# A change to a kernel

A Trainium2 kernel in raw Bass. Each change is traced through the code before it is run; then its result is given, and at the end why.

## The inputs

From the reference program:

~~~python
D_MODEL = 1024
BATCH = 1
SEQ = 256
DEPTH = 4
N_MIXERS = 3
HEAD_DIM = 64
N_HEADS = 12
MIX_WIDTH = N_HEADS * HEAD_DIM
N_MEM = 256
N_MEM_HEADS = 4
MEM_WIDTH = N_MEM_HEADS * HEAD_DIM
ROPE_DIM = HEAD_DIM // 4
ROPE_THETA = 500000.0
POS_OFFSET_RANGE = 8192
IDX_HEADS = 8
IDX_DIM = 64
TOPK_MAX = 256
QBLOCK_A = 64
DIL_PAIRS = ((128, 1), (512, 4), (2048, 16))
B_GROUP_HEADS = 4
B_V_DIM = MIX_WIDTH // B_GROUP_HEADS
MOBA_BLOCK = 256
MOBA_TOPK = 3
QBLOCK_C = 16
D_FF = -(-8 * D_MODEL // (3 * 256)) * 256
ALPHA = (2 * DEPTH) ** 0.25
BETA = (8 * DEPTH) ** -0.25
LN_EPS = 1e-5
WIDTH_A = 3 * MIX_WIDTH + IDX_HEADS * IDX_DIM + IDX_HEADS + IDX_DIM + MEM_WIDTH
WIDTH_BC = 3 * MIX_WIDTH + MEM_WIDTH
DEPTH_2 = 2
RW_HEADS = 8
RW_HEAD = 64
RW_DIM = RW_HEADS * RW_HEAD
RW_LORA_W = 64
RW_LORA_A = 64
RW_LORA_G = 128
RW_SPLITS = [RW_DIM, 2 * RW_DIM, 3 * RW_DIM, 3 * RW_DIM + RW_LORA_W,
             3 * RW_DIM + RW_LORA_W + RW_LORA_A]
SG_GROUPS = 4
SG_CHUNK = 128
def setup_inputs(seed=0):
    out = dict(first_inputs(seed))
    for name, value in second_inputs(seed + 1).items():
        if name != "x":
            out[name + "_2"] = value
    return out
def setup_inputs(seed=0):
    import zlib
    import numpy as np
    out = dict(_drawn_inputs(seed))
    spreads = {}
    factors = {'mem_ln_g': 8.0,
     'mem_ln_b': 5.239,
     'idx_kn_g': 6.04,
     'idx_kn_b': 8.0,
     'rw_w2_2': 8.0,
     'rw_a0_2': 2.786,
     'rw_k_k_2': 6.945,
     'rw_k_a_2': 4.851,
     'rw_gn_g_2': 8.0,
     'rw_gn_b_2': 8.0,
     'sg_ln_g_2': 8.0,
     'sg_ln_b_2': 8.0,
     'mla_q_norm_2': 8.0,
     'mla_kv_norm_2': 8.0,
     'moe_b_group_2': 8.0,
     'moe_b_expert_2': 8.0}
    for name, (base, spread) in spreads.items():
        noise = np.random.default_rng([zlib.crc32(name.encode()), seed]).standard_normal(out[name].shape)
        drawn = base * np.exp(spread * noise) if base else spread * noise
        out[name] = jnp.asarray(drawn.astype(out[name].dtype))
    for name, factor in factors.items():
        out[name] = (out[name] * factor).astype(out[name].dtype)
    return out
~~~

## The kernel

This version passes the check below. Parts that the changes do not touch are left out, as marked.

~~~python
import math
from contextlib import ExitStack, contextmanager
import numpy as np
import concourse.bass as bass
from concourse import mybir
ALU = mybir.AluOpType
ACT = mybir.ActivationFunctionType
AX = mybir.AxisListType
F32 = mybir.dt.float32
I32 = mybir.dt.int32
U32 = mybir.dt.uint32
P = 128
D = 1024
SEQ = 256
NT = SEQ // P
KD = D // P
# ... lines 17 to 44 left out
XA_HEADS = 4
GROUPS, PER_GROUP = 4, 8
EXPERTS = GROUPS * PER_GROUP
MOE_FF = 512
TOGETHER = 4
ROUNDS = EXPERTS // TOGETHER
PIECES = 6 * TOGETHER
PLACES = P // TOGETHER
COLUMNS = EXPERTS
# ... lines 54 to 76 stand in the diff
        earlier.append(taken.get(s))
        taken[s] = m
    for n, s in enumerate(oldest):
        assert taken[s] <= count - RING + n
    return places, earlier
FFN_UNITS = D_FF // (2 * P)
FFN_HELD = 6
FIRST_LAYERS = DEPTH
SECOND_LAYERS = DEPTH_2
ROOTS = NT * (1 + 2 * FIRST_LAYERS + len(range(0, FIRST_LAYERS, 3)) + 3 * SECOND_LAYERS
              + 3 * len(range(0, SECOND_LAYERS, 2)) + len(range(1, SECOND_LAYERS, 2)))
ROOTS_FIRST = NT * (1 + 2 * FIRST_LAYERS + len(range(0, FIRST_LAYERS, 3)))
ROOTS_MIXER = NT * 3
LAYER_NORMS = 1 + 2 * FIRST_LAYERS + 3 * SECOND_LAYERS
# ... lines 91 to 109 left out
    lo = ROUTER_CONST + CONST_AT[name][0] - CONST_AT["numbers"][0]
    return slice(lo, lo + CONST_AT[name][1])
def mixer_const(name):
    lo = CONST_AT[name][0] - CONST_AT["rw_masks"][0]
# ... lines 114 to 117 left out
        at, n = CONST_AT[name]
# ... lines 119 to 150 left out
    def __init__(self, sem, ahead=0):
        self.sem = sem
        self.n = -ahead
        self.turn = None
    def skip(self, k=1):
        self.n += k
    def next(self, k=1):
        self.n += k
        return self.value()
# ... lines 160 to 181 left out
def build(nc, A, out):
    ctx = ExitStack()
    with ctx:
        def sem(name):
            return ctx.enter_context(nc.semaphore(name))
        def psum(name, banks):
            return ctx.enter_context(nc.psum_tensor(name, [P, banks, 512], F32))
        ring = ctx.enter_context(nc.sbuf_tensor("ring", [P, RING, SLOT], F32))
        x = ctx.enter_context(nc.sbuf_tensor("x", [P, NT, D], F32))
        ident = ctx.enter_context(nc.sbuf_tensor("ident", [P, P], F32))
        causal = ctx.enter_context(nc.sbuf_tensor("causal", [P, NT, SEQ], F32))
        small = ctx.enter_context(nc.sbuf_tensor("small", [P, 128], F32))
# ... lines 194 to 199 left out
        def at(offset, *dims):
            n = math.prod(dims)
            assert offset + n <= ARENA, (offset, dims)
            v = arena[:, offset:offset + n]
            if len(dims) == 1:
                return v
            names = "abcde"[:len(dims)]
            return v.rearrange(f"p ({' '.join(names)}) -> p {' '.join(names)}",
                               **dict(zip(names, dims)))
        xT = at(0, KD, SEQ)
        mixT = at(2048, KD, SEQ)
        memT = at(4096, KD, SEQ)
        PROJ = 6144
# ... lines 213 to 286 left out
        PAIR = GATE + 768
        rowsT = at(PAIR, KD, P)
# ... lines 289 to 295 left out
        moe_sum = at(2048, NT, D)
        moe_x = at(PAIR + 4352, NT, 2, 4, P)
# ... lines 298 to 303 stand in the diff
        rwT = [at(RW, 4, 4, P), spare[:, 0, :].rearrange("p (a j s) -> p a j s", a=4, j=4)]
        rw_G = at(RW + 2048, NT, RW_HEADS, 4, RW_CHUNK)
# ... lines 306 to 335 left out
        latentT = at(2304, 4, SEQ)
        xa_v = at(PROJ, NT, D)
# ... lines 338 to 344 stand in the diff
        bn = small[:, 32:56].rearrange("p (t f) -> p t f", t=NT)
        mean_var = small[:, 56:60].rearrange("p (t f) -> p t f", t=NT)
# ... lines 347 to 355 left out
        angle = small[:, 96:112].rearrange("p (t f) -> p t f", t=NT)
        turns = small[:, 112:128].rearrange("p (t f) -> p t f", t=NT)
# ... lines 358 to 364 stand in the diff
        tr_full, tr_done = sem("tr_full"), sem("tr_done")
        ln_done = sem("ln_done")
# ... lines 367 to 381 left out
        first_products, first_copied = sem("first_products"), sem("first_copied")
        middle_products, unit_complete, unit_silu_done = sem("middle_products"), sem("unit_complete"), sem("unit_silu_done")
# ... lines 384 to 390 stand in the diff
        early_memory_done = sem("early_memory_done")
        rest_loaded = [sem(f"rest_loaded{n}") for n in range(SECOND_LAYERS)]
        rest_gate_up = [sem(f"rest_gate_up{n}") for n in range(SECOND_LAYERS)]
# ... lines 394 to 399 stand in the diff
        act_for_pe, act_for_vec = sem("act_for_pe"), sem("act_for_vec")
# ... lines 401 to 413 left out
        dve_step = sem("dve_step")
        root_asked, root_done = sem("root_asked"), sem("root_done")
# ... lines 416 to 421 stand in the diff
                return spare[:, s - MEMORY_PLACE, :]
            if s == VALUES_PLACE:
                return memT.rearrange("p k q -> p (k q)")
            return ring[:, s, :] if s < RING else extra[:, s - RING, :]
        def values_ahead(layer):
            return layer + 1 < SECOND_LAYERS
# ... lines 428 to 461 left out
        def _(sp):
            free = Tally(slots_used, ahead=RING)
            place = [0]
            def slot():
                if free.due():
                    sp.wait_ge(slots_used, free.value())
# ... lines 468 to 470 left out
            def load(s, lo, hi, src):
# ... lines 472 to 474 left out
                sp.dma_start(dst, src).then_inc(slot_full[s], 16)
# ... lines 476 to 481 left out
            def load_columns(w, c):
                load(slot(), 0, SLOT, w[:, c:c + 256].rearrange("(k p) n -> p k n", p=P))
# ... lines 484 to 486 left out
            def load_rows_out(w, kind):
                def heads(s, place_at, block, count):
                    for e in range(2):
                        first = 384 * (block // 3) + 192 * e + 64 * (block % 3)
                        dst = ring[64 * e:64 * e + 64, s, D * place_at:D * (place_at + count)].rearrange("p (j n) -> p j n", j=count)
                        sp.dma_start(dst, w[first:first + 64 * count, :].rearrange("(j r) n -> r j n", r=64)).then_inc(slot_full[s], 16)
# ... lines 493 to 504 left out
            def rows(v):
# ... lines 506 to 521 left out
            def load_moe(layer):
                s = slot()
                v = ring[:, s, 0:KD * 36].rearrange("p (k n) -> p k n", k=KD)
                for lo, hi, name in ((0, GROUPS, "moe_w_group_2"), (GROUPS, 36, "moe_w_expert_2")):
                    sp.dma_start(v[:, :, lo:hi], A[name][layer].rearrange("(k p) n -> p k n", p=P)).then_inc(slot_full[s], 16)
                load(s, 512, 516, rows(A["moe_b_group_2"][layer]))
                load(s, 516, 548, rows(A["moe_b_expert_2"][layer]))
# ... lines 529 to 541 stand in the diff
                def sources():
                    for i in range(ROUNDS):
                        for part in zip(*[pieces(i * TOGETHER + n, "(p k) n -> p k n") for n in range(TOGETHER)]):
# ... lines 545 to 551 stand in the diff
                        sp.wait_ge(slots_used, before + earlier[m] + 1)
                    elif s < RING:
                        sp.wait_ge(slots_used, before + (s - before) % RING - RING + 1)
# ... lines 555 to 560 stand in the diff
                        sp.wait_ge(logit_full, XA_HEADS * (layer + 1))
                    elif s == VALUES_PLACE and layer:
                        sp.wait_ge(pv_full, 2 * XA_HEADS * (layer + 1))
                    dst = slot_rows(s).rearrange("p (k n) -> p k n", k=src.shape[1])
                    if m < len(slots) - TOGETHER:
                        sp.dma_start(dst, src).then_inc(slot_full[s], 16)
                    else:
                        sp.dma_start(dst[:, :, 0:512], src[:, :, 0:512]).then_inc(first_half_loaded, 16)
                        last_halves.append((s, dst[:, :, 512:D], src[:, :, 512:D]))
                for s, dst, src in last_halves:
                    sp.dma_start(dst, src).then_inc(slot_full[s], 16)
                free.skip(len(slots))
                place[0] += len(slots)
                sp.wait_ge(overflow_known, layer + 1)
                overflow = sp.value_load(ints[0:1, 16 + layer:17 + layer], min_val=0, max_val=1)
                t_added = Tally(rest_added[layer])
                with sp.If(overflow):
# ... lines 578 to 584 stand in the diff
            def const(name):
                a, n = CONST_AT[name]
                return A["consts"][:, a:a + n]
            sp.dma_start(ident[:, :], const("ident")).then_inc(x_loaded, 16)
            sp.dma_start(x[:, 0, :], A["x"][0, 0:P, :]).then_inc(x_loaded, 16)
            sp.dma_start(x[:, 1, :], A["x"][0, P:2 * P, :]).then_inc(second_tile_loaded, 16)
            load_chunk(A["w_in_a"][0], *FIRST_CHUNKS[0][0])
            sp.dma_start(memrows, A["mem"][0].rearrange("(t p) d -> p t d", p=P)).then_inc(input_loaded, 16)
            sp.dma_start(causal[:, :, :].rearrange("p t k -> p (t k)"), const("causal")).then_inc(input_loaded, 16)
            sp.dma_start(inv_freq, const("inv_freq")).then_inc(input_loaded, 16)
            sp.dma_start(ints[:, 0:NT].bitcast(I32), A["positions"]).then_inc(input_loaded, 16)
# ... lines 596 to 618 left out
            for layer in range(SECOND_LAYERS):
                j = layer // 2
                if layer % 2 == 0:
# ... lines 622 to 631 left out
                    sp.dma_start(ring[0:64, s, 0:512], A["rw_w2_2"][j]).then_inc(slot_full[s], 16)
                    sp.dma_start(ring[64:128, s, 0:512], A["rw_a2_2"][j]).then_inc(slot_full[s], 16)
# ... lines 634 to 641 left out
                    load_chunk(w_in, *AB_LORA, per=KD)
# ... lines 643 to 648 left out
                    load(s, 0, 512, rows(A["rw_gn_g_2"][j]))
                    load(s, 512, 1024, rows(A["rw_gn_b_2"][j]))
                    for k in (512, 0):
                        for c in (0, 512):
# ... lines 653 to 659 stand in the diff
                    lo = CONST_AT["rope2_cos"][0]
                    load(s, 512, 576, A["consts"][:, lo:lo + 64])
# ... lines 662 to 668 left out
                if layer == 0:
                    load_linear(A["xa_wkv_2"][layer])
                else:
                    load_columns(A["xa_wkv_2"][layer], D)
                load_linear(A["xa_wq_2"][layer])
                load_linear(A["xa_wo_2"][layer])
# ... lines 675 to 681 stand in the diff
                sp.dma_start(out[0, t * P:(t + 1) * P, lo:hi], x[:, t, lo:hi]).then_inc(out_written, 16)
            sp.wait_ge(out_written, 16 * 3)
        @block.tensor
        def _(pe):
            full = [Tally(s) for s in slot_full]
            place = [0]
            t_proj = Tally(proj_done, ahead=2)
# ... lines 689 to 707 left out
            def slot(loads=1):
                s = place[0] % RING
                place[0] += 1
                pe.wait_ge(slot_full[s], full[s].next(16 * loads))
# ... lines 712 to 715 left out
            def mm(o, lhsT, rhs, start=True, stop=True, one_group=True):
                return nc.tensor.matmul(o, lhsT, rhs, start=start, stop=stop, skip_group_check=not one_group)
# ... lines 718 to 738 left out
            def output_products(kind, stored, behind_first, xT_free, loads=(1, 1, 1, 1), free_slots=0, bank_read=None):
                rows = []
# ... lines 741 to 743 left out
                def part(u, n):
# ... lines 745 to 913 left out
            def attend_pairs(pairs, between=None, behind_logits=None, banks_free=None, behind_turns=None):
                base, count = pairs_done[0], len(pairs)
                pairs_done[0] += count
                def logits(i):
                    j = base + i
                    parts, _, causal_pair = pairs[i]
# ... lines 920 to 942 left out
                def values(i):
                    j = base + i
                    _, v, causal_pair = pairs[i]
# ... lines 946 to 1018 left out
            def ffn(second_tile=None):
# ... lines 1020 to 1079 left out
                rows = {}
                def part(u, n):
# ... lines 1082 to 1136 left out
            def mixer_ab():
# ... lines 1138 to 1213 left out
                def products_of_rows(t, u):
# ... lines 1215 to 1217 left out
                    for i in range(2):
                        for j in range(2):
                            for o in range(2):
                                for e in range(2):
                                    rows = rwT[t][parts[o], 2 * u + i, :, parts[e]]
                                    last = mm(lin[parts[e], 2 * u + o, 256 * i + 128 * j:256 * i + 128 * j + 128], rows[:, 2 + j, :], rows[:, 0:2, :])
                    last.then_inc(gm_full, 1)
                    for i in range(2):
                        for o in range(2):
                            for e in range(2):
                                rows = rwT[t][parts[o], 2 * u + i, :, parts[e]]
# ... lines 1229 to 1414 left out
            def memory_attention(layer):
# ... lines 1416 to 1429 left out
                def first_scores():
                    pe.wait_ge(proj_done, t_proj.n + 1)
# ... lines 1432 to 1435 left out
                for h in range(0, XA_HEADS, 2):
                    for n in range(2):
                        cross_turn(h + n)
                    if h == 0:
                        pe.wait_ge(proj_done, t_proj.n + 2)
# ... lines 1441 to 1445 left out
            def memory_keys(o, w):
                for blk in range(2):
                    for k in range(KD):
                        last = mm(o[:, blk * SEQ:(blk + 1) * SEQ], w[:, k, blk * P:(blk + 1) * P], second_memT[:, k, :],
                                  start=k == 0, stop=k == KD - 1)
                return last
            def memory_values(o, w):
                for t in range(NT):
                    for k in range(KD):
                        yield mm(o[:, t * SEQ:(t + 1) * SEQ], second_memT[:, k, t * P:(t + 1) * P], w[:, k, :],
                                 start=k == 0, stop=k == KD - 1)
            def half_bank():
                pair = 2 * (lin_items[0] % 2)
                lin_items[0] += 1
                if t_proj.due():
                    pe.wait_ge(proj_done, t_proj.value())
# ... lines 1462 to 1473 left out
            def moe(layer):
# ... lines 1475 to 1477 left out
                def values(n):
                    for _ in range(n):
                        next(values_left, None)
                w = ring[:, s, 0:KD * 36].rearrange("p (k n) -> p k n", k=KD)
                for t in range(NT):
# ... lines 1483 to 1486 left out
                    o = sco[:, t, 0:36]
# ... lines 1488 to 1494 stand in the diff
                pe.wait_ge(vec_for_pe, t_vec.next())
# ... lines 1496 to 1506 left out
                slots, _ = expert_slots(place[0], layer)
                place[0] += len(slots)
# ... lines 1509 to 1525 stand in the diff
                        s = next(next_slot)
                        pe.wait_ge(slot_full[s], full[s].next(16))
                        parts.append(slot_rows(s).rearrange("p (k n) -> p k n", k=k))
                    return parts
                def gather(half):
                    for k in range(4):
                        for t in range(NT):
                            last = mm(trp[:, banks[half], k * P:(k + 1) * P], moe_x[:, t, half, k, :], gathering[:, t, :],
                                      start=t == 0, stop=t == NT - 1)
                    last.then_inc(tr_full, 1)
                def last_outputs():
                    last_slots = [next(next_slot) for _ in range(TOGETHER)]
                    for n in range(2):
                        if n == 0:
                            pe.wait_ge(first_half_loaded, 16 * TOGETHER * (layer + 1))
                        else:
                            for s in last_slots:
                                pe.wait_ge(slot_full[s], full[s].next(16))
# ... lines 1544 to 1568 left out
                pe.wait_ge(x_ordered, layer + 1)
                pe.wait_ge(selected, t_selected.next())
                t_y.skip(NT)
                for i in range(ROUNDS):
# ... lines 1573 to 1597 left out
                    if i == 1 and values_ahead(layer):
                        pe.wait_ge(early_memory_done, len(EARLY_MEMORY))
# ... lines 1600 to 1608 left out
                    elif values_ahead(layer):
                        pe.wait_ge(proj_done, t_proj.n + 2)
                    pe.wait_ge(tr_done, t_columns.next())
                    for half in range(2):
# ... lines 1613 to 1625 left out
                        if half == 0:
                            pe.wait_ge(tr_done, t_columns.next())
                            if i + 1 < ROUNDS:
# ... lines 1629 to 1634 left out
                tr_items[0] += 4 * ROUNDS
                t_tr.skip(4 * ROUNDS)
                pe.wait_ge(pair_out, t_out.next())
# ... lines 1638 to 1650 stand in the diff
                        pe.wait_ge(rest_added[layer], t_added.next())
                        for f in range(4):
# ... lines 1653 to 1667 left out
            for layer in range(FIRST_LAYERS):
# ... lines 1669 to 1700 left out
                def memory_heads_inside():
                    next(scores_left)
                    yield
                    pe.wait_ge(proj_done, memory_ready)
                    memory_heads()
                    yield
                def heads_inside():
# ... lines 1708 to 1712 left out
                    pe.wait_ge(proj_done, memory_ready)
# ... lines 1714 to 1824 left out
        def _(act):
            used = Tally(slots_used)
# ... lines 1827 to 1861 left out
            def attend_pairs(kinds, between=None):
                base, count = pairs_done[0], len(kinds)
# ... lines 1864 to 1939 left out
            def mixer_ab():
# ... lines 1941 to 1954 left out
                def shift(which):
                    lo, n = AB_MIXED[which]
                    dst = shifted[which]
                    act.wait_ge(proj_done, proj_items[0])
# ... lines 1959 to 1975 left out
                def exponents(t):
# ... lines 1977 to 1982 left out
                    nc.scalar.activation(rw_decay[:, t, :, :].rearrange("p a b -> p (a b)"), sco[:, t, 0:8], ACT.Exp).then_inc(act_for_vec, 1)
                def shift_values(t):
                    lo, n = AB_VALUES
                    act.wait_ge(proj_done, proj_items[0])
# ... lines 1987 to 2006 left out
                for level in range(1, 6):
                    for t in range(NT):
                        act.wait_ge(t1_full, NT * (level - 1) + t + 1)
                        nc.scalar.activation(rw_T1[:, t, :, :].rearrange("p h k -> p (h k)"), lin[:, t, :], ACT.Copy).then_inc(t1_done, 1)
                for t in range(NT):
                    act.wait_ge(z_full, t + 1)
                    nc.scalar.activation(rw_Z[:, t, :], sco[:, t, :], ACT.Copy).then_inc(z_done, 1)
                def correction(t, e):
                    rs = slice(64 * e, 64 * e + 64)
                    act.wait_ge(sa_full, 2 * t + e + 1)
                    nc.scalar.activation(rw_SA[rs, :, :], lin[rs, 0:2, 256 * t:256 * t + 256], ACT.Copy, scale=-1.0).then_inc(sa_done, 1)
                correction(0, 0)
                act.wait_ge(wt_full, 1)
                for t in range(NT):
                    nc.scalar.activation(rw_WT[:, t, :].rearrange("p (a e s) -> p e a s", a=4, e=2),
                                         sco[:, :, 256 * t:256 * t + 256].rearrange("p e (a s) -> p e a s", a=4), ACT.Copy).then_inc(wt_done, 1)
                for t, e in ((0, 1), (1, 0), (1, 1)):
# ... lines 2024 to 2026 left out
                    nc.scalar.activation(rw_rS[rs, t, :].rearrange("p (a o d) -> p o a d", o=2, d=64),
                                         sco[rs, :, 256 * t:256 * t + 256].rearrange("p o (a d) -> p o a d", a=4), ACT.Copy).then_inc(rs_done, 1)
# ... lines 2029 to 2032 left out
            def evacuate_columns(dst, chunks, scale=1.0):
                for c in chunks:
                    act.wait_ge(slots_used, used.next(2))
# ... lines 2036 to 2038 left out
                    nc.scalar.activation(dst[:, 4 * c:4 * c + 4, :].rearrange("p a b -> p (a b)"),
                                         lin[:, pair:pair + 2, :].rearrange("p a b -> p (a b)"), ACT.Copy, scale=scale).then_inc(proj_done, 1)
            def evacuate_half(dst):
                act.wait_ge(slots_used, used.next())
                pair = 2 * (lin_items[0] % 2)
                lin_items[0] += 1
                proj_items[0] += 1
                nc.scalar.activation(dst, lin[:, pair, :].rearrange("p (a b) -> p a b", a=2), ACT.Copy).then_inc(proj_done, 1)
            def mla():
                def evacuate_full(dst, scale=1.0):
# ... lines 2049 to 2052 left out
                    src = lin[:, pair:pair + 2, :]
                    if dst.shape[1] == 4:
# ... lines 2055 to 2061 stand in the diff
                evacuate_full(mla_qr)
                for b in range(0, 16, 4):
# ... lines 2064 to 2066 left out
                used.skip(2 + 2)
# ... lines 2068 to 2092 left out
            def moe(layer):
# ... lines 2094 to 2096 left out
                last.then_inc(x_ordered, 1)
# ... lines 2098 to 2105 left out
                def gathered():
                    for half in range(2):
                        act.wait_ge(tr_full, t_tr.next())
                        nc.scalar.activation(rowsT[:, 4 * half:4 * half + 4, :].rearrange("p a b -> p (a b)"), trp[:, banks[half], :],
                                             ACT.Copy).then_inc(tr_done, 1)
                gathered()
                if values_ahead(layer):
                    even_lin()
                    used.skip(1)
                    lin_items[0] += 1
# ... lines 2116 to 2128 stand in the diff
                    act.wait_ge(tr_full, t_tr.next())
                    nc.scalar.activation(spreadT.rearrange("p a b -> p (a b)"), trp[:, banks[1], 0:NT * P], ACT.Copy).then_inc(tr_done, 1)
                    if i + 1 < ROUNDS:
                        gathered()
                    if i == ROUNDS - 1:
                        act.wait_ge(lin_full, t_lin.next())
                        nc.scalar.activation(pair_y[:, 0:512], lin[:, 0, :], ACT.Copy).then_inc(pair_out, 1)
                        act.wait_ge(slots_used, used.next(2 * TOGETHER))
                        nc.scalar.activation(pair_y[:, 512:D], lin[:, 1, :], ACT.Copy).then_inc(pair_out, 1)
                        break
                    act.wait_ge(slots_used, used.next(2 * TOGETHER))
                    nc.scalar.activation(pair_y, lin[:, 0:2, :].rearrange("p a b -> p (a b)"), ACT.Copy).then_inc(pair_out, 1)
                    if i == 0:
                        act.wait_ge(overflow_known, layer + 1)
                        overflow = act.value_load(ints[0:1, 16 + layer:17 + layer], min_val=0, max_val=1)
# ... lines 2144 to 2149 stand in the diff
                            nc.scalar.activation(rest_silu_g, sco[:, 0, 0:SEQ], ACT.Silu).then_inc(rest_silu[layer], 1)
            columns(xT)
# ... lines 2152 to 2225 left out
            for layer in range(SECOND_LAYERS):
# ... lines 2227 to 2230 left out
                used.skip(4 + 1)
                tile_columns(xT, 0)
                if layer == 0:
                    used.skip(1)
                    columns(second_memT)
                tile_columns(xT, 1)
                memory_attention(layer)
                used.skip(4 + 1)
# ... lines 2239 to 2245 stand in the diff
                    used.skip(1)
        @block.gpsimd
        def _(pool):
# ... lines 2249 to 2254 left out
            def find_roots(count, n):
# ... lines 2256 to 2274 left out
            def make_rows(matrix, sums):
# ... lines 2276 to 2280 left out
                nc.gpsimd.tensor_tensor(fourth, w21, second, ALU.subtract).then_inc(rows_made, 1)
            def make_heads(quarter, sums):
# ... lines 2283 to 2287 left out
                nc.gpsimd.tensor_tensor(fourth, h12, second, ALU.subtract).then_inc(heads_made, 1)
            def projection_sums(kind):
                slots, stored, xT_free = projection_slots.pop(0)
                for u, (s, loaded) in enumerate(slots):
                    pool.wait_ge(slot_full[s], loaded)
# ... lines 2293 to 2317 left out
        def _(dve):
            used = Tally(slots_used)
# ... lines 2320 to 2343 left out
            def own_slot(loads):
                s = place[0] % RING
                passed(1, loads)
                dve.wait_ge(slot_full[s], ring_fill[s])
# ... lines 2348 to 2360 left out
            def normalise(rows, t, s, dst=None):
                dst = rows if dst is None else dst
                for h in range(2):
                    last = V.bn_stats(bn[:, t, h * 6:h * 6 + 6], rows[:, t, h * 512:(h + 1) * 512])
                last.then_inc(dve_step, 1)
                dve.wait_ge(dve_step, t_step.next())
                scaled(rows, t, s, dst)
            def scaled(rows, t, s, dst=None):
                dst = rows if dst is None else dst
# ... lines 2370 to 2376 stand in the diff
                                       ALU.mult, ALU.add).then_inc(ln_done, 1)
            def add_and_normalise(alpha):
                complete = used.n
# ... lines 2380 to 2448 left out
            def attend_pairs(masks, blocks, between=None):
                base, count = pairs_done[0], len(masks)
# ... lines 2451 to 2911 left out
            def route(layer):
# ... lines 2913 to 2924 left out
                for t in range(NT):
# ... lines 2926 to 2937 left out
                    V.tensor_tensor(router[:, t, 10:11], top8[:, t, 1:2], top8[:, t, 0:1], ALU.subtract).then_inc(vec_for_act, 1)
# ... lines 2939 to 2978 left out
            def moe(layer):
# ... lines 2980 to 3002 left out
                    V.tensor_scalar(moe_sum[:, t, :], x[:, t, :], ALPHA_2, None, ALU.mult).then_inc(y_added, 1)
# ... lines 3004 to 3010 stand in the diff
                    used.skip(2 * TOGETHER)
# ... lines 3012 to 3016 left out
                    if i + 1 < ROUNDS:
# ... lines 3018 to 3036 left out
                with dve.If(overflow):
# ... lines 3038 to 3041 left out
                    with rounds(dve, EXPERTS, {t_rest_silu: 4, t_output: 1, t_added: 1}) as i:
                        for f in range(4):
                            dve.wait_ge(rest_silu[layer], t_rest_silu.next())
                            V.tensor_tensor(rest_hT[:, f, :], rest_silu_g, sco[:, 0, SEQ:2 * SEQ], ALU.mult).then_inc(rest_hidden[layer], 1)
# ... lines 3046 to 3056 left out
                for t in (1, 0):
# ... lines 3058 to 3060 left out
                    V.bn_aggr(mean_var[:, t, :], bn[:, t, :]).then_inc(dve_step, 1)
# ... lines 3062 to 3067 left out
                def centred(t):
                    V.scalar_tensor_tensor(x[:, t, :], moe_sum[:, t, :], mean_var[:, t, 0:1], ring[:, s, 0:D],
                                           ALU.subtract, ALU.mult).then_inc(dve_step, 1)
# ... lines 3071 to 3103 left out
            whole = [rope_tmp[:, 0, 0:16], rope_tmp[:, 0, 16:32]]
            V.tensor_scalar(whole[0], small[:, 96:112], 1 / (2 * math.pi), 0.25, ALU.mult, ALU.add).then_inc(dve_step, 1)
# ... lines 3106 to 3228 left out
~~~

## The check

Each version is built for the chip and then run in the instruction-level simulator with its race detector on. The run must end, and the outputs must be finite and agree with the reference within bounds. A version can fail by a data race, a semaphore race, a deadlock, NaN or inf, wrong values, a read of memory that it has not written, or a refusal by the build. The simulator fills memory that was never written with NaN and refuses most reads of bytes that still belong to an earlier tile.

## Change 1, to the kernel above

~~~diff
--- before.py
+++ after.py
@@ -54,23 +54,26 @@
 RING = 12
 SLOT = 2048
 EXPERT_EXTRA = 6
-VALUES_PLACE, MEMORY_PLACE, KEYS_PLACE, X_PLACE = [RING + EXPERT_EXTRA + n for n in range(4)]
-EARLY_MEMORY = (256, 768, D + 256, D + 768)
+VALUES_PLACE, MEMORY_PLACE, KEYS_PLACE, X_PLACE, COLUMNS_PLACE = [RING + EXPERT_EXTRA + n for n in range(5)]
+EARLY_MEMORY = (0, D + 512)
 def expert_slots(first, layer):
     oldest = [(first + s) % RING for s in range(RING)]
     free = [RING + s for s in range(EXPERT_EXTRA)]
     if layer + 1 < SECOND_LAYERS:
-        once = free + [VALUES_PLACE] + oldest[0:4] + [KEYS_PLACE] + oldest[4:] + [X_PLACE]
-        cycle = free + oldest + [X_PLACE]
-        count = ROUNDS * PIECES + len(EARLY_MEMORY)
+        once = free + [VALUES_PLACE] + oldest[0:4] + [KEYS_PLACE] + oldest[4:10] + [COLUMNS_PLACE] + oldest[10:] + [X_PLACE]
+        cycle = free + oldest[0:10] + [COLUMNS_PLACE] + oldest[10:] + [X_PLACE]
+        count = ROUNDS * PIECES + 2 * len(EARLY_MEMORY)
     else:
         once = []
-        cycle = free + [MEMORY_PLACE] + oldest[0:6] + [KEYS_PLACE, VALUES_PLACE] + oldest[6:] + [X_PLACE]
+        cycle = free + [MEMORY_PLACE] + oldest[0:6] + [KEYS_PLACE, VALUES_PLACE] + oldest[6:11] + [COLUMNS_PLACE] + oldest[11:] + [X_PLACE]
         count = ROUNDS * PIECES
     rest = count - len(once)
     whole = rest - rest % len(cycle)
     ring_first = [s for s in oldest if s in cycle[:rest - whole]]
     last = ring_first + [s for s in cycle[:rest - whole] if s not in ring_first]
+    elsewhere = [s for s in cycle if s not in oldest]
+    if len(last) <= len(elsewhere):
+        last = elsewhere[:len(last)]
     places = once + cycle * (whole // len(cycle)) + last
     taken, earlier = {}, []
     for m, s in enumerate(places):
@@ -298,6 +301,7 @@
         EXTRA = PAIR + 4352 + NT * D
         extra = at(EXTRA, EXPERT_EXTRA, SLOT)
         rest_silu_g = at(EXTRA + 2 * SLOT, SEQ)
+        rest_xT = ring[:, 6, :].rearrange("p (k q) -> p k q", k=KD)
         rest_hT = at(EXTRA + 2 * SLOT + 512, 4, SEQ)
         p_ab = at(PROJ, NT, AB_IN)
         RW = PROJ + NT * AB_IN
@@ -338,7 +342,8 @@
         xa_qT = at(PROJ + 2048, KD, SEQ)
         second_memT = spare[:, 0, :].rearrange("p (k q) -> p k q", k=KD)
         xa_kT = spare[:, 1, :].rearrange("p (k q) -> p k q", k=KD)
-        xa_head_v = [xa_v[:, :, 0:256]] + [at(4096 + 512 * n, NT, 256) for n in range(XA_HEADS - 1)]
+        xa_late_v = at(4096, NT, 512)
+        xa_head_v = [xa_v[:, :, 0:256], at(5120, NT, 256)] + [xa_late_v[:, :, 256 * n:256 * n + 256] for n in range(2)]
         root_in, root_out, root_power = roots[:, 0:2, :], roots[:, 2:4, :], roots[:, 4, :]
         rope_cos = small[:, 0:16].rearrange("p (t f) -> p t f", t=NT)
         rope_sin = small[:, 16:32].rearrange("p (t f) -> p t f", t=NT)
@@ -358,7 +363,7 @@
         lin = psum("lin", 4)
         trp = psum("trp", 2)
         sco = psum("sco", 2)
-        slot_full = [sem(f"slot_full{s}") for s in range(X_PLACE + 1)]
+        slot_full = [sem(f"slot_full{s}") for s in range(COLUMNS_PLACE + 1)]
         slots_used = sem("slots_used")
         x_loaded, second_tile_loaded, input_loaded = sem("x_loaded"), sem("second_tile_loaded"), sem("input_loaded")
         proj_done = sem("proj_done")
@@ -384,7 +389,7 @@
         rows_made, heads_made = sem("rows_made"), sem("heads_made")
         rows_summed, rows_sums_used = sem("rows_summed"), sem("rows_sums_used")
         selected, selection_used = sem("selected"), sem("selection_used")
-        x_ordered = sem("x_ordered")
+        x_ordered, columns_read = sem("x_ordered"), sem("columns_read")
         first_half_loaded = sem("first_half_loaded")
         pair_out, combined, y_added = sem("pair_out"), sem("combined"), sem("y_added")
         overflow_known = sem("overflow_known")
@@ -394,6 +399,8 @@
         rest_silu = [sem(f"rest_silu{n}") for n in range(SECOND_LAYERS)]
         rest_hidden = [sem(f"rest_hidden{n}") for n in range(SECOND_LAYERS)]
         rest_output = [sem(f"rest_output{n}") for n in range(SECOND_LAYERS)]
+        rest_turned = [sem(f"rest_turned{n}") for n in range(SECOND_LAYERS)]
+        rest_columns = [sem(f"rest_columns{n}") for n in range(SECOND_LAYERS)]
         rest_added = [sem(f"rest_added{n}") for n in range(SECOND_LAYERS)]
         gm_full, gm_done = sem("gm_full"), sem("gm_done")
         vec_for_pe, vec_for_act = sem("vec_for_pe"), sem("vec_for_act")
@@ -416,6 +423,8 @@
         pool_step = sem("pool_step")
         out_written = sem("out_written")
         def slot_rows(s):
+            if s == COLUMNS_PLACE:
+                return xT.rearrange("p k q -> p (k q)")
             if s == X_PLACE:
                 return x[:, :, :].rearrange("p t d -> p (t d)")
             if s in (MEMORY_PLACE, KEYS_PLACE):
@@ -529,13 +538,13 @@
                 lo, hi = CONST_AT[ROUTER_PARTS[0]][0], sum(CONST_AT[ROUTER_PARTS[-1]])
                 load(s, ROUTER_CONST, ROUTER_CONST + hi - lo, A["consts"][:, lo:hi])
                 if values_ahead(layer):
-                    load_columns(A["xa_wkv_2"][layer + 1], D + 512)
-                def pieces(e, order):
+                    load_columns(A["xa_wkv_2"][layer + 1], D + 256)
+                def pieces(e, order, down_order=None):
                     for name in ("moe_w_gate_2", "moe_w_up_2"):
                         for k in range(2):
                             yield A[name][layer, e, k * 512:(k + 1) * 512, :].rearrange(order, p=P)
                     for f in range(2):
-                        yield A["moe_w_down_2"][layer, e, f * 256:(f + 1) * 256, :].rearrange(order, p=P)
+                        yield A["moe_w_down_2"][layer, e, f * 256:(f + 1) * 256, :].rearrange(down_order or order, p=P)
                 slots, earlier = expert_slots(place[0], layer)
                 before = place[0]
                 last_halves = []
@@ -545,7 +554,8 @@
                             yield from part
                         if i == 0 and values_ahead(layer):
                             for c in EARLY_MEMORY:
-                                yield A["xa_wkv_2"][layer + 1][:, c:c + 256].rearrange("(k p) n -> p k n", p=P)
+                                for k in range(0, D, 512):
+                                    yield A["xa_wkv_2"][layer + 1][k:k + 512, c:c + 512].rearrange("(k p) n -> p k n", p=P)
                 for m, src in enumerate(sources()):
                     s = slots[m]
                     if earlier[m] is not None:
@@ -555,6 +565,8 @@
                     elif s == X_PLACE:
                         sp.wait_ge(x_ordered, layer + 1)
                         sp.wait_ge(y_added, layer * NT * (ROUNDS + 2) + NT)
+                    elif s == COLUMNS_PLACE:
+                        sp.wait_ge(columns_read, layer + 1)
                     elif s == MEMORY_PLACE or s < RING + EXPERT_EXTRA and layer:
                         sp.wait_ge(slots_used, before - RING + 2)
                     elif s == KEYS_PLACE:
@@ -578,7 +590,7 @@
                     sp.wait_ge(slots_used, place[0])
                     with rounds(sp, EXPERTS, {t_added: 1}) as i:
                         sp.wait_ge(rest_added[layer], t_added.next())
-                        for n, src in enumerate(pieces(i, "(k p) n -> p k n")):
+                        for n, src in enumerate(pieces(i, "(p k) n -> p k n", "(k p) n -> p k n")):
                             dst = ring[:, n, :].rearrange("p (k n) -> p k n", k=src.shape[1])
                             sp.dma_start(dst, src).then_inc(rest_loaded[layer], 16)
                     sp.wait_ge(rest_added[layer], t_added.next())
@@ -653,7 +665,7 @@
                             load(slot(), 0, SLOT, A["ab_w_out_2"][j][k:k + 512, c:c + 512].rearrange("(k p) n -> p k n", p=P))
                 else:
                     load_linear(A["mla_w_in_2"][j])
-                    load_columns(A["xa_wkv_2"][layer], 512)
+                    load_columns(A["xa_wkv_2"][layer], 768)
                     s = slot()
                     load(s, 0, 256, rows(A["mla_q_norm_2"][j]))
                     load(s, 256, 512, rows(A["mla_kv_norm_2"][j]))
@@ -675,7 +687,7 @@
                 load_ln(A["ln2_g_2"][layer], A["ln2_b_2"][layer])
                 load_moe(layer)
                 if layer + 1 < SECOND_LAYERS:
-                    load_columns(A["xa_wkv_2"][layer + 1], 0)
+                    load_columns(A["xa_wkv_2"][layer + 1], 512)
                 load_ln(A["ln3_g_2"][layer], A["ln3_b_2"][layer])
             for n, (t, lo, hi) in enumerate(((1, 0, D), (0, 0, 512), (0, 512, D))):
                 sp.wait_ge(ln_done, NT * (LAYER_NORMS - 1) + n + 1)
@@ -1488,7 +1500,9 @@
                     for k in range(KD):
                         if t == 1 and k == 4:
                             await_transposes()
-                        mm(o, xT[:, k, t * P:(t + 1) * P], w[:, k, :], start=k == 0, stop=False)
+                        last = mm(o, xT[:, k, t * P:(t + 1) * P], w[:, k, :], start=k == 0, stop=False)
+                    if t == NT - 1:
+                        last.then_inc(columns_read, 1)
                     mm(o, ring[:, s, router_const("one")], ring[:, s, 512:548], start=False).then_inc(pe_for_vec, 1)
                 earlier, every = ring[:, s, router_const("earlier")], ring[:, s, router_const("all")]
                 first_places, second_places, counts = [lin[:, 3, COLUMNS * n:COLUMNS * n + COLUMNS] for n in range(3)]
@@ -1509,17 +1523,22 @@
                 next_slot = iter(slots)
                 def early_memory():
                     for n, c in enumerate(EARLY_MEMORY):
-                        s = next(next_slot)
-                        pe.wait_ge(slot_full[s], full[s].next(16))
-                        if n >= 2:
-                            pe.wait_ge(early_memory_done, n - 1)
-                        w = slot_rows(s).rearrange("p (k n) -> p k n", k=KD)
-                        if c < D:
-                            last = memory_keys(lin[:, 2 + n % 2, :], w)
-                        else:
-                            for last in memory_values(lin[:, 2 + n % 2, :], w):
-                                pass
-                        last.then_inc(slots_used, 1)
+                        w = []
+                        for _ in range(2):
+                            s = next(next_slot)
+                            pe.wait_ge(slot_full[s], full[s].next(16))
+                            w.append(slot_rows(s).rearrange("p (k n) -> p k n", k=4))
+                        pe.wait_ge(early_memory_done, n)
+                        for part in range(4 if c < D else 2):
+                            for k in range(KD):
+                                if c < D:
+                                    last = mm(lin[:, 2 + part // 2, part % 2 * SEQ:part % 2 * SEQ + SEQ], w[k // 4][:, k % 4, part * P:part * P + P],
+                                              second_memT[:, k, :], start=k == 0, stop=k == KD - 1)
+                                else:
+                                    last = mm(lin[:, 2 + part, :], second_memT[:, k, part * P:part * P + P], w[k // 4][:, k % 4, :],
+                                              start=k == 0, stop=k == KD - 1)
+                                if part == (3 if c < D else 1) and k % 4 == 3:
+                                    last.then_inc(slots_used, 1)
                 def expert_parts(k):
                     parts = []
                     for _ in range(TOGETHER):
@@ -1638,13 +1657,21 @@
                 t_loaded, t_hidden, t_added = Tally(rest_loaded[layer]), Tally(rest_hidden[layer]), Tally(rest_added[layer])
                 with pe.If(overflow):
                     pe.wait_ge(y_added, t_y.n + 2)
+                    for n in range(KD // 2):
+                        if n >= 2:
+                            pe.wait_ge(rest_columns[layer], n - 1)
+                        for k in range(2 * n, 2 * n + 2):
+                            for t in range(NT):
+                                last = nc.tensor.transpose(trp[:, n % 2, k % 2 * SEQ + t * P:k % 2 * SEQ + t * P + P], moe_x[:, t, k // 4, k % 4, :], ident[:, :])
+                        last.then_inc(rest_turned[layer], 1)
+                    pe.wait_ge(rest_columns[layer], KD // 2)
                     with rounds(pe, EXPERTS, {t_loaded: 96, t_hidden: 4, t_added: 1}):
                         pe.wait_ge(rest_loaded[layer], t_loaded.next(96))
                         for f in range(4):
                             for slots, lo in (((0, 1), 0), ((2, 3), SEQ)):
                                 for k in range(KD):
                                     wk = ring[:, slots[k // 4], :].rearrange("p (k n) -> p k n", k=4)
-                                    last = mm(sco[:, 0, lo:lo + SEQ], wk[:, k % 4, f * P:(f + 1) * P], xT[:, k, :],
+                                    last = mm(sco[:, 0, lo:lo + SEQ], wk[:, k % 4, f * P:(f + 1) * P], rest_xT[:, k, :],
                                               start=k == 0, stop=k == KD - 1)
                             last.then_inc(rest_gate_up[layer], 1)
                             pe.wait_ge(rest_hidden[layer], t_hidden.next())
@@ -2055,7 +2082,7 @@
                         src = src.rearrange("p a (b c) -> p (a b) c", b=2)
                     nc.scalar.activation(dst, src, ACT.Copy, scale=scale).then_inc(proj_done, 1)
                 evacuate_linear(D, MLA_IN, mla_p)
-                evacuate_half(xa_kT[:, 4:6, :])
+                evacuate_half(xa_kT[:, 6:8, :])
                 used.skip(1)
                 for b in range(0, 4, 2):
                     evacuate_transposes(latentT[:, b:b + 2, :])
@@ -2116,13 +2143,14 @@
                     proj_items[0] += 1
                 for i in range(ROUNDS):
                     if i == 1 and values_ahead(layer):
-                        for n, dst in enumerate((xa_kT[:, 2:4, :], xa_kT[:, 6:8, :], xa_head_v[1], xa_head_v[3])):
-                            act.wait_ge(slots_used, used.next())
-                            nc.scalar.activation(dst, lin[:, 2 + n % 2, :].rearrange("p (a b) -> p a b", a=2), ACT.Copy).then_inc(early_memory_done, 1)
+                        act.wait_ge(slots_used, used.next(2))
+                        nc.scalar.activation(xa_kT[:, 0:4, :].rearrange("p (n a) b -> p n (a b)", n=2), lin[:, 2:4, :], ACT.Copy).then_inc(early_memory_done, 1)
+                        act.wait_ge(slots_used, used.next(2))
+                        nc.scalar.activation(xa_late_v, lin[:, 2:4, :], ACT.Copy).then_inc(early_memory_done, 1)
                     act.wait_ge(slots_used, used.next(2 * TOGETHER))
                     nc.scalar.activation(pair_silu, sco[:, 0, :], ACT.Silu).then_inc(silu_done, 1)
                     if i == 0 and values_ahead(layer):
-                        nc.scalar.activation(xa_head_v[2], lin[:, 0, :].rearrange("p (t n) -> p t n", t=NT), ACT.Copy).then_inc(proj_done, 1)
+                        nc.scalar.activation(xa_head_v[1], lin[:, 0, :].rearrange("p (t n) -> p t n", t=NT), ACT.Copy).then_inc(proj_done, 1)
                     used.skip(2 * TOGETHER)
                     act.wait_ge(tr_full, t_tr.next())
                     nc.scalar.activation(pair_hT.rearrange("p a b -> p (a b)"), trp[:, banks[0], :], ACT.Copy).then_inc(tr_done, 1)
@@ -2144,6 +2172,10 @@
                 tr_items[0] += 4 * ROUNDS
                 t_gate_up = Tally(rest_gate_up[layer])
                 with act.If(overflow):
+                    for n in range(KD // 2):
+                        act.wait_ge(rest_turned[layer], n + 1)
+                        nc.scalar.activation(rest_xT[:, 2 * n:2 * n + 2, :].rearrange("p k q -> p (k q)"), trp[:, n % 2, :],
+                                             ACT.Copy).then_inc(rest_columns[layer], 1)
                     with rounds(act, EXPERTS, {t_gate_up: 4}):
                         for f in range(4):
                             act.wait_ge(rest_gate_up[layer], t_gate_up.next())
@@ -2239,7 +2271,7 @@
                 moe(layer)
                 if layer + 1 < SECOND_LAYERS:
                     even_lin()
-                    evacuate_half(xa_kT[:, 0:2, :])
+                    evacuate_half(xa_kT[:, 4:6, :])
                     used.skip(1)
                     columns(xT)
                 else:
@@ -2370,7 +2402,10 @@
                 V.bn_aggr(mean_var[:, t, :], bn[:, t, :]).then_inc(dve_step, 1)
                 dve.wait_ge(dve_step, t_step.next())
                 rstd = ask_root(mean_var[:, t, 1:2], ALU.add, LN_EPS)
-                V.scalar_tensor_tensor(dst[:, t, :], rows[:, t, :], mean_var[:, t, 0:1], ring[:, s, 0:D], ALU.subtract, ALU.mult).then_inc(dve_step, 1)
+                for lo in range(0, D, 256):
+                    ins = V.scalar_tensor_tensor(dst[:, t, lo:lo + 256], rows[:, t, lo:lo + 256], mean_var[:, t, 0:1], ring[:, s, lo:lo + 256],
+                                                 ALU.subtract, ALU.mult)
+                ins.then_inc(dve_step, 1)
                 dve.wait_ge(dve_step, t_step.next())
                 dve.wait_ge(root_done, t_root.next())
                 V.scalar_tensor_tensor(dst[:, t, :], dst[:, t, :], rstd, ring[:, s, D:2 * D],
@@ -3004,7 +3039,7 @@
                 slots = expert_slots(place[0], layer)[0]
                 for i in range(ROUNDS):
                     if i == 1 and values_ahead(layer):
-                        used.skip(len(EARLY_MEMORY))
+                        used.skip(2 * len(EARLY_MEMORY))
                     dve.wait_ge(silu_done, t_silu.next())
                     dve.wait_ge(slots_used, used.next(4 * TOGETHER))
                     V.tensor_tensor(pair_h, pair_silu, sco[:, 1, :], ALU.mult).then_inc(h_done, 1)
~~~

### Trace

1. The hunks in the diff's order.
   - Places: `COLUMNS_PLACE` = 22 is added, `EARLY_MEMORY` becomes (0, 1536), and `once`, `cycle`, `count` and `last` change.
   - `rest_xT` is ring slot 6.
   - `xa_late_v` covers arena 4096..5120, and head 1's values move to 5120..5632.
   - `slot_full` grows to 23. New semaphores are `columns_read`, `rest_turned` and `rest_columns`. `slot_rows(22)` is `xT`.
   - Loads: the column starts change, `pieces` gains a down order, early memory is cut by rows, and there is a wait for place 22.
   - The overflow load uses "(p k)" for gate and up. MLA loads columns 768, and columns 512 follow the experts.
   - PE: the router increments `columns_read`, `early_memory` is rewritten, and the overflow branch transposes `moe_x`.
   - ACT: the evacuation targets change, and the overflow branch copies `trp` to `rest_xT`.
   - DVE: the layer norm's first pass is split in four, and the skip becomes `2 * len(EARLY_MEMORY)`.

2. Place lists, layer 0: `once` has 6+1+4+1+6+1+2+1 = 22 entries and `cycle` has 6+10+1+2+1 = 20. `count` is 192+4 = 196, so rest is 174, whole 160 and the remainder 14. `ring_first` is oldest[0:8] at places 182..189. The assert needs `taken[s] <= 184 + n`, and 182+n satisfies it; oldest[8:12] were last taken before 182. `elsewhere` has 8 entries, fewer than 14, so `last` stands.

3. Place lists, layer 1: `cycle` has 23 entries, 192 = 8·23 + 8, and `elsewhere` has 11. `last` becomes the 6 extra slots, MEMORY and KEYS. The last ring place is oldest[11] at 161+21 = 182, at most 191. The last four slots are extra 4, extra 5, MEMORY and KEYS; each has an `earlier` and gets the release wait.

4. Is `xT` overwritten while still read? The first use of place 22 waits `columns_read >= layer + 1`. PE increments it on the matmul k = 7 of t = 1, the last printed router read of `xT`. The Trainium skill's tensor-engine page says that matmuls complete in program order, so t = 0 and the earlier k are covered. The old overflow reader of `xT` now reads `rest_xT`. ACT wrote `xT` before PE read it, so the DMA is ordered after that writer too. Afterwards `columns(xT)` rewrites it from transposes of the next x, which depends on every expert output. This closes.

5. Can the new wait stall SP? In layer 0 place 22 is taken at m = 18, before oldest[10], the router's slot. The router needs only slots loaded before the experts, so `columns_read` rises without SP's further loads. In layer 1 the place precedes oldest[11], again the router's slot. At m = 22 the extra slot waits `before + 1`, which PE's release of place 0 meets. No cycle follows.

6. Early memory: SP yields, for c = 0 and 1536, rows 0..511 and 512..1023 by 512 columns, hence four pieces at m = 24..27 (extra 2..5). PE takes two slots per turn with k=4 views of 4·512 = 2048. `w[k // 4][:, k % 4, ...]` is chunk k, as `second_memT[:, k, :]` expects. For keys, part 0 goes to bank 2 columns 0..255 and part 3 to bank 3 columns 256..511. For values, parts 0 and 1 fill banks 2 and 3.

7. Releases: the increments fall at k = 3 and k = 7 of the final part, after every reader of each slot. ACT waits `used.next(2)` twice, four in all; DVE skips 4; SP counts 4 through `len(slots)`. For n = 1 PE waits `early_memory_done >= 1`, so banks 2 and 3 are not refilled before the key copy. The later wait is `len(EARLY_MEMORY)` = 2, matching two increments. Only layer 0 runs this.

8. Destinations: the key copy views `xa_kT[:, 0:4, :]` as [P, 2, 512], the two banks in block order. Columns 512 go to blocks 4:6 and columns 768 to 6:8, so all eight blocks come from the right weights. Values: D goes to head 0, D+256 to `xa_head_v[1]`, and D+512 to heads 2 and 3 in `xa_late_v`. All sixteen 128-column parts are covered once.

9. Does memT's region clash? In layer 0 `VALUES_PLACE` appears only in `once`, at m = 6, a gate piece of round 0. ACT writes `xa_head_v[1]` after waiting for round 0's gate and up releases, and `xa_late_v` at i = 1. The union of value addresses, 4096..5632, is the same as before.

10. Overflow input: is the feature order right? `moe_x[:, t, half, k, :]` is multiplied in the rounds with "(p k)" weights, so column p holds feature 512·half + 4p + k. Its transpose puts that feature on partition p, and the overflow gate and up loads now use "(p k)" too. Down keeps "(k p)", as `rest_hT[:, f, :]` comes from weight columns f·128 + p. The orders agree.

11. Banks of that branch: n = 0 fills `trp` bank 0 and n = 1 bank 1; n = 2 waits `rest_columns >= 1`, and n = 3 waits 2. ACT copies after `rest_turned >= n + 1`. Before reading, PE waits 4 = `KD // 2`. Column k%2·256 + t·128 fits `rest_xT`'s (k q). PE waited for ACT's copies of the round's transposes through `t_columns`, which covers bank reuse.

12. Is ring slot 6 free? Overflow loads use slots 0..5. PE has consumed all expert pieces before its transposes, and ACT writes only after those. SP's later ring loads follow its `rest_added` wait after the rounds, which follows PE's last read of `rest_xT`. This closes.

13. Layer norm: four `scalar_tensor_tensor` cover 0..1023 in 256s, and the last one increments `dve_step` once, so the tally is unchanged. VectorE is strict FIFO on the skill's PSUM page, and the printed `bn_stats` pair already signals by its last instruction alone. Each chunk reads and writes the same columns, so in-place use is safe.

14. Unprinted: `ring_fill`'s length on DVE, and the total of semaphores, which grows by six. Neither shows a fault in the printed lines.

15. Weighing: no step met a failure. The riskiest access is the expert DMA into `xT`, closed by `sp.wait_ge(columns_read, layer + 1)` against the increment on the router's last matmul over `xT`. The forecast is a pass, with the left-out bookkeeping as the remaining doubt.

Verdict before the run: it passes the check (chance of passing: 83 in 100).

### Result

The version failed with a data race.

~~~text
RaceCondition: Single-core race (core 0)
WRITE(ring) without proper synchronization with prior op READ(ring) which is PE instruction #6569, but this WRITE is only synchronized with PE instructions through #6567. The current op is SDMA packets on HWDGE queue of SP (qSPDynamicHW) engines 0,1,2,3,4,5,6,7,8,9,10,11,12,13,14,15 (#503 on engine 0).
Prior Instruction I-9426 :  PE Matmult out=[dt.float32@sco_set+66048:[[1024, 32], [1, 512]]] in=[dt.float32@ring_set+5632:[[24576, 128], [1, 512]], dt.float32@arena_set+7872:[[25600, 128], [1, 32]]] start_tensor_calc=False stop_tensor_calc=True tile_size=(128, 32) tile_position=(0, 64)  update:S[slots_used]++1
Current Instruction I-1036 :  SP DMACopy wait:S[slots_used]>=447 out=[dt.float32@ring_set+4096:[[24576, 128], [256, 8], [1, 256]]] in=[dt.float32@in_xa_wkv_2_set+2097664:[[2048, 128], [262144, 8], [1, 256]]] queue=qSPDynamicHW mode=Copy oob_is_err=True cce_op=AluOpType.bypass single_packet=False ant_dge_precooked=True  update:S[slot_full2]+=16
~~~

## Trying a fix

The message: SP's load of `xa_wkv_2` layer 1, columns 512, into ring slot 2 waits `slots_used` >= 447, PE #6567; the up-weight matmul reading slot 2 is #6569. In `expert_slots` layer 0 has `count` 196, so 447 = `before` + 196 - 12 + 1 gives `before` 262 and `oldest[0]` = slot 10. The next load takes (262 + 196) % 12 = 2, `oldest[4]`. The longer `once` and `cycle` leave a 14-entry `last`, putting `oldest[4:8]` at 186..189, past limits 184..187. Step 2 and the assert compare `oldest[n]`, though 196 % 12 = 4. This repair orders by the slots that really follow and checks those. Rotating by the two spare entries gives `oldest[4:8]` 184..187 and keeps reuse 12 places apart; a later wait at one load would only hide the list's error.

~~~diff
--- before.py
+++ after.py
@@ -70,5 +70,8 @@
     rest = count - len(once)
     whole = rest - rest % len(cycle)
-    ring_first = [s for s in oldest if s in cycle[:rest - whole]]
+    following = [(first + count + n) % RING for n in range(RING)]
+    ring_first = [s for s in following if s in cycle[:rest - whole]]
+    cut = len(ring_first) - max(0, rest - whole - RING)
+    ring_first = ring_first[cut:] + ring_first[:cut]
     last = ring_first + [s for s in cycle[:rest - whole] if s not in ring_first]
     elsewhere = [s for s in cycle if s not in oldest]
@@ -80,5 +83,5 @@
         earlier.append(taken.get(s))
         taken[s] = m
-    for n, s in enumerate(oldest):
+    for n, s in enumerate(following):
         assert taken[s] <= count - RING + n
     return places, earlier
~~~

Layer 0's tail becomes `oldest[2:8]`, then `oldest[0:2]`, at 182..189, then the six extra slots. Every following load's limit is met, `oldest[4]` exactly at 184, and the assert now tests this. The new risk is a stall: place 184 waits for the release of 172 in the same round, likely given before the second up group is needed. Layer 1's list is unchanged, but the failed run had not shown its later accesses, which could hide another fault. Chance of passing: 80 in 100.

The patched version passed the check.

The pass confirms that the reordered tail meets the wait of every following load, and that the stall feared from left-out lines did not occur; the patched version was not run on a chip. The patch cures the fault and keeps the whole change. It gives up some slack: `oldest[2:8]` are reused 12 places on, not 14. The try's "would only hide the list's error" is too strong: a later wait would truly order that load, and one just high enough for it would leave three more. The changed assert was not tested alone.

## Why change 1 failed

A ring slot's last piece must be released within the count that the next load of that slot waits for; the rule comes from the code's slot accounting and the message. Before the change the remainder was four extra slots, and `oldest[4]` stood at 183, within 184. The Trainium skill's overview calls unsynchronised access to one memory a real hazard, so a chip could corrupt these weights (not run).

The trace in hindsight. Step 2 went wrong. It closed on "The assert needs `taken[s] <= 184 + n`, and 182+n satisfies it", taking for granted that the place after the experts falls on `oldest[0]`. The step had just found `count` to be 196, and PE's `s = place[0] % RING` with `place[0] += len(slots)` shows how far the ring turns. Testing `oldest[4]` against the first wait's limit exposes the fault.

Step 12 checked only the overflow path's later ring loads and did not test the ordinary next load. Step 3's layer 1 conclusion stands, because 192 % 12 = 0 keeps `oldest` in order there; the patched version leaves that list as it was. Step 9 misstates a wait: before ACT writes `xa_head_v[1]` it has waited only for round 0's gate releases, by `used.next(2 * TOGETHER)`; the up releases are skipped after it. That suffices, because m = 6 is a gate piece. Step 15's claim that no step met a failure falls with step 2.

To carry over. When a change reorders the tail of a ring schedule, test each slot's last use against the place that next takes it, with the ring turned by count % RING, and do not accept an assert until its indexing matches that order.
